# A change to a kernel

A Trainium2 kernel in raw Bass. Each change is traced through the code before it is run; then its result is given, and at the end why.

## The inputs

From the reference program:

~~~python
D_MODEL = 1024
BATCH = 1
SEQ = 256
DEPTH = 2
HEAD_DIM = 64
FOX_HEADS = 4
NSA_HEADS = 6
NSA_KV_HEADS = 2
DSA_HEADS = 6
MIX_WIDTH = (FOX_HEADS + NSA_HEADS + DSA_HEADS) * HEAD_DIM
ROPE_THETA = 10000.0
Q_BLOCK = 128
NSA_Q_BLOCK = 64
CMP_LEN = 32
CMP_STRIDE = 16
CMP_HIDDEN = 2 * HEAD_DIM
SEL_BLOCK = 64
SEL_TOPN = 16
WINDOW = 512
IDX_HEADS = 4
IDX_DIM = 64
DSA_TOPK = 256
N_EXPERTS = 64
N_GROUPS = 8
TOPK_GROUPS = 4
MOE_TOPK = 8
EXPERT_DIM = 256
SHARED_DIM = 256
ROUTED_SCALE = 2.5
MOE_BLOCK = 256
ALPHA = (2 * DEPTH) ** 0.25
BETA = (8 * DEPTH) ** -0.25
LN_EPS = 1e-5
NEG = -1e30
FORCE = 1e6
N_IN = sum(width for _, width in SEGMENTS)
kernel_name = 'hybrid_fox_nsa_dsa_moe_deepnorm'
_drawn_inputs = setup_inputs
def setup_inputs(seed: int = 0) -> dict:
    key = jax.random.key(seed)
    ks = jax.random.split(key, 24)
    def nrm(k, shape, scale):
        return jax.random.normal(k, shape, jnp.float32) * scale
    L = DEPTH
    return {
        'x': nrm(ks[0], (BATCH, SEQ, D_MODEL), 1.0),
        'w_in': nrm(ks[1], (L, D_MODEL, N_IN), D_MODEL ** -0.5),
        'fox_forget_bias': 3.0 + nrm(ks[2], (L, FOX_HEADS), 0.5),
        'cmp_pos_k': nrm(ks[3], (L, CMP_LEN, HEAD_DIM), 0.1),
        'cmp_w1_k': nrm(ks[4], (L, CMP_LEN * HEAD_DIM, CMP_HIDDEN), (CMP_LEN * HEAD_DIM) ** -0.5),
        'cmp_w2_k': nrm(ks[5], (L, CMP_HIDDEN, HEAD_DIM), CMP_HIDDEN ** -0.5),
        'cmp_pos_v': nrm(ks[6], (L, CMP_LEN, HEAD_DIM), 0.1),
        'cmp_w1_v': nrm(ks[7], (L, CMP_LEN * HEAD_DIM, CMP_HIDDEN), (CMP_LEN * HEAD_DIM) ** -0.5),
        'cmp_w2_v': nrm(ks[8], (L, CMP_HIDDEN, HEAD_DIM), CMP_HIDDEN ** -0.5),
        'w_out': nrm(ks[9], (L, MIX_WIDTH, D_MODEL), MIX_WIDTH ** -0.5 * BETA),
        'ln1_g': 1.0 + nrm(ks[10], (L, D_MODEL), 0.01),
        'ln1_b': nrm(ks[11], (L, D_MODEL), 0.01),
        'w_router': nrm(ks[12], (L, D_MODEL, N_EXPERTS), D_MODEL ** -0.5),
        'b_router': nrm(ks[13], (L, N_EXPERTS), 0.01),
        'w_gate': nrm(ks[14], (L, N_EXPERTS, D_MODEL, EXPERT_DIM), D_MODEL ** -0.5),
        'w_up': nrm(ks[15], (L, N_EXPERTS, D_MODEL, EXPERT_DIM), D_MODEL ** -0.5),
        'w_down': nrm(ks[16], (L, N_EXPERTS, EXPERT_DIM, D_MODEL), EXPERT_DIM ** -0.5 * BETA),
        'ws_gate': nrm(ks[17], (L, D_MODEL, SHARED_DIM), D_MODEL ** -0.5),
        'ws_up': nrm(ks[18], (L, D_MODEL, SHARED_DIM), D_MODEL ** -0.5),
        'ws_down': nrm(ks[19], (L, SHARED_DIM, D_MODEL), SHARED_DIM ** -0.5 * BETA),
        'ln2_g': 1.0 + nrm(ks[20], (L, D_MODEL), 0.01),
        'ln2_b': nrm(ks[21], (L, D_MODEL), 0.01),
    }
def setup_inputs(seed=0):
    import zlib
    import numpy as np
    out = dict(_drawn_inputs(seed))
    spreads = {}
    factors = {'cmp_pos_k': 4.265}
    for name, (base, spread) in spreads.items():
        noise = np.random.default_rng([zlib.crc32(name.encode()), seed]).standard_normal(out[name].shape)
        drawn = base * np.exp(spread * noise) if base else spread * noise
        out[name] = jnp.asarray(drawn.astype(out[name].dtype))
    for name, factor in factors.items():
        out[name] = (out[name] * factor).astype(out[name].dtype)
    return out
~~~

## The kernel

This version passes the check below. Parts that the changes do not touch are left out, as marked.

~~~python
import numpy as np
import concourse.bass as bass
from concourse import mybir
from contextlib import ExitStack
F32 = mybir.dt.float32
F32R = mybir.dt.float32r
BF16 = mybir.dt.bfloat16
I32 = mybir.dt.int32
ALU = mybir.AluOpType
ACT = mybir.ActivationFunctionType
AX = mybir.AxisListType.X
P = 128
DEPTH, D, T = 2, 1024, 256
TT = T // P
KD = D // P
HD = 64
FOX, NSA, GRP, DSA, IDX = 4, 6, 2, 6, 4
REP = NSA // GRP
SCALE = HD ** -0.5
PIECE = 256
N_IN_PIECES, N_OUT_PIECES = 11, 4
RING = 5
CMP_LEN, CMP_STRIDE = 32, 16
NC = (T - CMP_LEN) // CMP_STRIDE + 1
CPAIRS = CMP_LEN // 2
TOPK = min(256, T // 4)
NE, EF = 64, 256
# ... lines 28 to 30 left out
SLOTS = 64
ROUNDS = T // SLOTS
EW = KD * 2 * EF + (EF // P) * D
EGU = KD * 2 * EF
# ... lines 35 to 43 left out
T_IQ, T_IK, T_DK, T_FQ, T_FK, T_NQ, T_KS, T_DQ, T_KW = 0, 2, 3, 4, 6, 8, 11, 12, 15
V_W, V_D, V_MISC, V_S, V_F = 0, 128, 192, 218, 346
VCOLS = 602
M_F, M_G, M_W = V_MISC, V_MISC + 4, V_MISC + 22
UNITS = ([("fox", 0, 0), ("fox", 1, 1)]
# ... lines 49 to 57 left out
class Order:
    def __init__(self, eng, sem):
        self.eng, self.sem, self.n = eng, sem, 0
    def mark(self, ins):
        self.n += 1
        ins.then_inc(self.sem, 1)
    def link(self, ins):
        self.mark(ins)
        self.eng.wait_ge(self.sem, self.n)
    def settle(self):
        if self.n:
            self.eng.wait_ge(self.sem, self.n)
    def restart(self):
        self.settle()
        self.eng.sem_clear(self.sem)
        self.n = 0
def build(nc, x, pieces, rows, small, moe_w, ws, router, lnw, consts, out, dbg=None):
    ctx = ExitStack()
    with ctx:
        at = [(nc.sbuf_base + 63) // 64 * 64]
        def place(name, shape, dt=F32, where=None):
            size = int(np.prod(shape[1:])) * (2 if dt == BF16 else 4)
            size = (size + 31) // 32 * 32
            start = at[0] if where is None else where[0]
            t = nc.alloc_sbuf_tensor_at(name, shape, dt, offset=start)
            if where is None:
                at[0] += size
            else:
                where[0] += size
            return t
        ex = [place(f"expert_weights{s}", [P, 2, EW]) for s in range(2)]
        ring_at = at[0]
        piece = [place(f"piece{s}", [P, KD, PIECE]) for s in range(RING)]
        moe_at, ring_end = [ring_at], at[0]
        x_sb = place("x_sb", [P, TT, D])
# ... lines 93 to 101 left out
        probT = place("probT", [P, 2, 3 * P])
        vbuf = place("vbuf", [P, TT, VCOLS])
# ... lines 104 to 125 left out
        ident = place("ident", [P, P])
        identb = place("identb", [P, P], BF16)
        cmask = place("cmask", [P, P], BF16)
        upper = place("upper", [P, TT, T])
        rope_cs = place("rope_cs", [P, 2, TT, HD])
        misc_c = place("misc_c", [P, TT * 16 + TT + SLOTS])
# ... lines 132 to 134 left out
        ones = place("ones", [P, P])
        assert at[0] <= nc.sbuf_usable_end, (at[0], nc.sbuf_usable_end)
        cmask_f = place("cmask_f", [P, P], where=[ring_at])
        wsh = place("shared_weights", [P, EW], where=[shared_at])
        lnp = place("ln_rows", [P, 2, D], where=[ln_at])
# ... lines 140 to 161 stand in the diff
            s = ctx.enter_context(nc.semaphore(name))
            names.append(s)
            return s
        once = ctx.enter_context(nc.semaphore("constants_loaded"))
        stored = ctx.enter_context(nc.semaphore("output_stored"))
        piece_ld = [sem(f"piece_loaded{s}") for s in range(RING)]
        gu_ld = [sem(f"gate_up_loaded{s}") for s in range(2)]
        dn_ld = [sem(f"down_loaded{s}") for s in range(2)]
        small_ld, ln_ld, ws_ld, wr_ld = sem("smalls_loaded"), sem("ln_rows_loaded"), sem("shared_loaded"), sem("router_loaded")
        xt_ps, xt_sb = sem("x_transposed"), sem("xT_ready")
        proj = sem("projected")
        out_dve, out_act = sem("projection_rotated"), sem("projection_copied")
        hq_dve, hq_act = sem("rotated_heads"), sem("plain_heads")
        turned, turned_out = sem("heads_transposed"), sem("heads_in_sbuf")
        dots, dots_out = sem("index_dots"), sem("index_relu")
        dots_free = sem("index_relu_used")
        dmask_ready = sem("dsa_mask_ready")
        misc_rd, gate_exp, gates_ready = sem("misc_ready"), sem("gate_exp"), sem("gates_ready")
        fabs, fln, lf_ready, cum, c_ready = sem("fox_abs"), sem("fox_ln"), sem("fox_log_forget"), sem("fox_cumsum"), sem("fox_rows_ready")
        blk_ready, hid, gelu_u, gelu_e, gelu_ready = sem("cmp_blocks"), sem("cmp_hidden"), sem("gelu_arg"), sem("gelu_exp"), sem("gelu_ready")
        kv_ps, kv_sb = sem("cmp_kv"), sem("cmp_kv_sb")
        sc_ps, sc_sub, sc_exp, pc_ready = sem("cmp_scores"), sem("cmp_shifted"), sem("cmp_exp"), sem("cmp_probs")
        s_ready, m_ready, e_ready, p_ready = sem("scores"), sem("row_max"), sem("exps"), sem("probs")
# ... lines 185 to 198 stand in the diff
        def ps_proj(c, t):
            return bank[(2 * c + t) % 4][:, 0:PIECE]
        def proj_out(c):
            if c in ROPE_PIECES:
                return out_dve, 2 * ROPE_PIECES.index(c) + 1
# ... lines 204 to 225 left out
        with nc.Fori(0, DEPTH) as layer:
            def of(t):
                return t[bass.ds(layer, 1)]
            with nc.Block() as block:
                @block.sync
                def _(sp):
                    sp.dma_start(smalls[:, :], of(small).rearrange("l p c -> p (l c)")).then_inc(small_ld, 16)
                    sp.dma_start(biases[:, :], of(rows)[0].partition_broadcast(P)).then_inc(small_ld, 16)
                    def load_piece(n):
# ... lines 235 to 240 left out
                        sp.dma_start(piece[n % RING][:, :, :],
                                     of(pieces)[0, n].rearrange("p (k c) -> p k c", k=KD)).then_inc(piece_ld[n % RING], 16)
                    def load_pair(s, which, pair):
                        a, b, ld = ((0, EGU, gu_ld), (EGU, EW, dn_ld))[which]
                        sp.dma_start(ex[s][:, :, a:b],
                                     of(moe_w)[0, bass.ds(pair * 2, 2), :, a:b].rearrange("e p c -> p e c")).then_inc(ld[s], 16)
# ... lines 247 to 263 left out
                    with sp.Fori(1, PAIRS // 2) as i:
                        for s in range(2):
                            sp.wait_ge(main.gu, 2 * i + (s - 1))
                            load_pair(s, 0, 2 * i + s)
                            sp.wait_ge(main.dn, 2 * i + (s - 1))
                            load_pair(s, 1, 2 * i + s)
                    sp.wait_ge(main.sc, PAIRS)
                    more = sp.value_load(flag[0:1, 0:1], min_val=0, max_val=1)
                    with sp.If(more > 0):
                        with sp.Fori(0, ROUNDS - 1) as r:
                            with sp.Fori(0, PAIRS) as n:
                                sp.wait_ge(over.sc, r * PAIRS + n + 1)
                                sp.dma_start(ex[0][:, :, :], of(moe_w)[0, bass.ds(n * 2, 2)].rearrange("e p c -> p e c")).then_inc(over_ld, 16)
# ... lines 277 to 280 left out
                def _(pe):
                    def turn_x(first):
                        for g in range(4):
                            t, k0 = g // 2, (g % 2) * 4
                            b = bank[4 + g % 2]
                            if g >= 2:
                                pe.wait_ge(xt_sb, first + g - 1)
                            elif first:
                                pe.wait_ge(ln_done, TT)
                            for j in range(4):
                                mm = pe.transpose(b[:, j * P:(j + 1) * P], x_sb[:, t, (k0 + j) * P:(k0 + j + 1) * P], ident[:, :])
                            mm.then_inc(xt_ps, 1)
                        pe.wait_ge(xt_sb, first + 4)
                    def project(c):
                        pe.wait_ge(piece_ld[c % RING], 16 * (c // RING + 1))
                        for t in range(TT):
# ... lines 297 to 299 left out
                            for k in range(KD):
                                mm = pe.matmul(ps_proj(c, t), xT[:, k, t * P:(t + 1) * P], piece[c % RING][:, k, :],
                                               start=(k == 0), stop=(k == KD - 1))
                            mm.then_inc(proj, 1)
                    turns = [(c, t) for c in TURNED for t in range(TT)]
                    def turn_heads(c):
                        for t in range(TT):
# ... lines 307 to 309 left out
                            if j >= 2:
                                pe.wait_ge(turned_out, j - 1)
                            b, src = bank[4 + j % 2], hq[:, (2 * c + t) % 4, :]
                            for q in range(1 if c == 3 else 2):
# ... lines 314 to 322 stand in the diff
                        return mm
                    def index_dots(i):
                        if i == 0:
                            pe.wait_ge(turned_out, 4)
# ... lines 327 to 329 left out
                    def fox_rows():
                        pe.wait_ge(lf_ready, 1)
                        pe.wait_ge(dots_out, 4)
                        for h in range(FOX):
                            o = bank[6 + h // 2][0:1, (h % 2) * T:(h % 2 + 1) * T]
                            for t in range(TT):
                                mm = pe.matmul(o, fz[:, 3, t * 4 + h:t * 4 + h + 1], upper[:, t, :], start=(t == 0), stop=(t == TT - 1))
                        mm.then_inc(cum, 1)
# ... lines 338 to 358 left out
                    for kv in range(2):
# ... lines 360 to 365 left out
                        for i in range(CPAIRS):
                            mm = pe.matmul(hidden[:, kv * GRP * NC:(kv + 1) * GRP * NC], w1[:, i * P:(i + 1) * P],
                                      blkT[:, kv, i, :, :].rearrange("p g c -> p (g c)"), start=(i == 0), stop=(i == CPAIRS - 1))
                        mm.then_inc(hid, 1)
                    turn_heads(10)
                    def cmp_kv():
# ... lines 372 to 377 left out
                        for g in range(GRP):
                            mm = pe.matmul(bank[7][0:NC, 64 + g * HD:64 + (g + 1) * HD], hv[:, g * NC:(g + 1) * NC], smalls[:, HD:2 * HD], start=True, stop=True)
                        mm.then_inc(kv_ps, 1)
                    def cmp_scores():
                        pe.wait_ge(kv_sb, 2)
                        for t in range(TT):
                            for r in range(REP):
                                for g in range(GRP):
                                    rows_ = slice(g * HD, (g + 1) * HD)
                                    c0 = (t * REP + r) * 16
                                    mm = pe.matmul(bank[6 + g][:, c0:c0 + NC], qkT[rows_, T_NQ + r, t * P:(t + 1) * P], kcT[rows_, 0:NC], start=True, stop=True)
                        mm.then_inc(sc_ps, 1)
                    def scores(u):
                        kind, o, i = UNITS[u]
                        b0, b1 = bank[2 * (u % 2)], bank[2 * (u % 2) + 1]
# ... lines 393 to 401 left out
                        def fox(h, b, q, a, w):
                            c0 = (2 * i + h) * T
# ... lines 404 to 411 left out
                        pair_dots(b0, b1, tq, tk, after).then_inc(s_ready, 1)
                    def values(kind, h, i):
                        c = {"fox": V_F + (2 * i + h) * HD, "slc": V_S + h * HD, "win": V_W + h * HD, "dsa": V_D}[kind]
                        return slice(c, c + HD)
                    def turn_probs(v):
# ... lines 417 to 421 left out
                        if what == "unit":
                            pe.wait_ge(p_ready, u + 1)
                            for h in range(2):
                                for j in range(3):
                                    mm = pe.transpose(bank[4 + h][:, j * P:(j + 1) * P], prob[:, u % 2, h, j * P:(j + 1) * P], ident[:, :])
                        else:
                            pe.wait_ge(pc_ready, 1)
                            for g in range(GRP):
                                for t in range(TT):
                                    mm = pe.transpose(bank[4][0:NC, (g * TT + t) * P:(g * TT + t + 1) * P], pc[:, t, u * GRP + g, 0:NC], ident[:, :])
                        mm.then_inc(pt_ps, 1)
                    def add_values(v):
                        what, u = TURNS[v]
                        pe.wait_ge(pt_sb, v + 1)
                        if what == "unit":
                            kind, o, i = UNITS[u]
                            first, last = kind != "win", kind not in ("slc", "win")
                            if first and o >= 2:
# ... lines 440 to 449 stand in the diff
                                mm = pe.matmul(bank[6 + o % 2][g * HD:(g + 1) * HD, 0:T], vc_sb[0:NC, g, :],
                                               probT[0:NC, :, :].rearrange("p h c -> p (h c)")[:, g * T:(g + 1) * T], start=False, stop=True, skip_group_check=True)
                        mm.then_inc(pv, 1)
                    scores(0)
# ... lines 454 to 456 left out
                    for v, (what, u) in enumerate(TURNS):
# ... lines 458 to 462 left out
                    for n in range(N_OUT_PIECES):
# ... lines 464 to 466 left out
                        for t in range(TT):
                            for k in range(KD):
                                mm = pe.matmul(bank[2 * t + n // 2][:, (n % 2) * PIECE:(n % 2 + 1) * PIECE],
                                               xT[:, k, t * P:(t + 1) * P], piece[m % RING][:, k, :], start=(k == 0), stop=(k == KD - 1))
                        mm.then_inc(mix, 1)
                    turn_x(4)
                    pe.wait_ge(wr_ld, 16)
                    for t in range(TT):
                        for k in range(KD):
                            mm = pe.matmul(bank[6][:, t * NE:(t + 1) * NE], xT[:, k, t * P:(t + 1) * P], wr[:, k, :], start=(k == 0), stop=(k == KD - 1))
                    mm.then_inc(logits, 1)
                    pe.wait_ge(ws_ld, 16)
                    for f in range(4):
                        for k in range(KD):
                            mm = pe.matmul(bank[4 + f // 2][:, (f % 2) * T:(f % 2 + 1) * T], wsh[:, k * 2 * EF + f * P:k * 2 * EF + (f + 1) * P],
                                           xT[:, k, :], start=(k == 0), stop=(k == KD - 1))
                    mm.then_inc(sh_ps, 1)
                    pe.wait_ge(sel_ready, 1)
                    sel0, sel1 = rt[:, 2, 0, :], rt[:, 2, 1, :]
                    pe.matmul(bank[7][:, 0:NE], upper[:, 0, 0:P], sel0, start=True, stop=True)
                    pe.matmul(bank[7][:, NE:2 * NE], upper[:, 0, P:T], sel0, start=True, stop=False)
                    pe.matmul(bank[7][:, NE:2 * NE], upper[:, 1, P:T], sel1, start=False, stop=True)
                    pe.matmul(bank[7][0:1, 2 * NE:3 * NE], ones[:, 0:1], sel0, start=True, stop=False)
                    pe.matmul(bank[7][0:1, 2 * NE:3 * NE], ones[:, 0:1], sel1, start=False, stop=True).then_inc(ranks, 1)
                    pe.wait_ge(sh_h, 1)
                    for t in range(TT):
                        for c in range(2):
                            for f in range(2):
                                mm = pe.matmul(bank[2 * t + c][:, :], shT[:, f, t * P:(t + 1) * P], wsh[:, EGU + f * D + c * 512:EGU + f * D + (c + 1) * 512],
# ... lines 496 to 528 stand in the diff
                        pe.wait_ge(sw.yl, k)
                        pe.wait_ge(sw.hotT, k)
                        for t in range(TT):
                            for c in range(2):
                                for y in (y_hi, y_lo):
                                    mm = pe.matmul(bank[2 * t + c][:, :], hotT[par][:, t * P:(t + 1) * P], y[:, c * 512:(c + 1) * 512],
                                                   start=False, stop=False, skip_group_check=True)
                        mm.then_inc(sw.sc, 1)
                    def step(s, n, i, first=False, last=False):
                        pe.wait_ge(gu_ld[s], 16 * i + 16)
                        gate_up(main, s, ex[s], n + 1)
                        if not last:
                            if not first:
# ... lines 542 to 555 stand in the diff
                    step(0, 0, 0, first=True)
                    with pe.Fori(0, PAIRS // 2 - 1) as i:
                        step(1, 2 * i + 1, i)
                        step(0, 2 * i + 2, i + 1)
                    step(1, PAIRS - 1, PAIRS // 2 - 1, last=True)
                    add_back(main, 1, PAIRS)
                    more = pe.value_load(flag[0:1, 0:1], min_val=0, max_val=1)
                    with pe.If(more > 0):
                        pe.nop().then_inc(over.sc, 1)
                        with pe.Fori(0, ROUNDS - 1) as r:
                            with pe.Fori(0, PAIRS) as n:
                                k = r * PAIRS + n + 1
# ... lines 568 to 573 stand in the diff
                        pe.nop()
                    pe.nop()
                @block.scalar
                def _(act):
                    own = Order(act, act_own)
                    def copy_xT(first):
                        for g in range(4):
                            t, k0 = g // 2, (g % 2) * 4
                            act.wait_ge(xt_ps, first + g + 1)
                            act.copy(xT[:, k0:k0 + 4, t * P:(t + 1) * P], bank[4 + g % 2][:, :].rearrange("p (k c) -> p k c", k=4)).then_inc(xt_sb, 1)
                    def read_plain(c):
                        for t in range(TT):
                            act.wait_ge(proj, 2 * c + t + 1)
                            ps, slot = ps_proj(c, t), (2 * c + t) % 4
                            if c == 2:
                                act.copy(vbuf[:, t, 0:V_S], ps[:, 0:V_S]).then_inc(out_act, 1)
                            elif c == 6:
                                act.copy(vbuf[:, t, V_F:V_F + PIECE], ps).then_inc(out_act, 1)
                            elif c == 3:
                                act.wait_ge(turned, 2 + t + 1)
                                act.copy(hq[:, slot, 0:P], ps[:, 0:P]).then_inc(hq_act, 1)
                                act.copy(vbuf[:, t, V_S:V_S + P], ps[:, P:2 * P]).then_inc(out_act, 1)
                            else:
                                if c == 5:
                                    act.wait_ge(turned, 4 + t + 1)
                                act.copy(hq[:, slot, :], ps).then_inc(hq_act, 1)
# ... lines 600 to 628 left out
                    def misc():
                        own.settle()
                        act.wait_ge(out_act, 2)
                        for t in range(TT):
                            act.activation(gates[:, t, :], vbuf[:, t, M_G:M_G + 18], ACT.Exp, scale=-1.0).then_inc(gate_exp, 1)
# ... lines 634 to 636 left out
                    def fox_rows_out():
                        act.wait_ge(cum, 1)
                        act.wait_ge(proj, 2 * N_IN_PIECES)
                        for b in range(2):
                            o = slice(b * 512, (b + 1) * 512)
                            act.activation(c_rows[0:1, 0, o], bank[6 + b][0:1, :], ACT.Copy, scale=1 / SCALE).then_inc(c_ready, 1)
                            act.activation(c_rows[0:1, 1, o], bank[6 + b][0:1, :], ACT.Copy, scale=-1 / SCALE).then_inc(c_ready, 1)
# ... lines 644 to 662 left out
                    act.activation(hgelu[:, 2, :], hgelu[:, 1, :], ACT.Exp, scale=1.0).then_inc(gelu_e, 1)
                    act.wait_ge(kv_ps, 1)
                    act.copy(kcT[:, 0:NC], bank[7][:, 0:NC]).then_inc(kv_sb, 1)
                    act.copy(vc_sb[0:NC, :, :], bank[7][0:NC, 64:64 + P].rearrange("p (g c) -> p g c", g=GRP)).then_inc(kv_sb, 1)
                    act.wait_ge(sc_sub, 1)
                    act.activation(pc[:, :, :, 0:NC], pc[:, :, :, 0:NC], ACT.Exp, scale=SCALE).then_inc(sc_exp, 1)
# ... lines 669 to 680 left out
                    for v, (what, u) in enumerate(TURNS):
# ... lines 682 to 689 left out
                        else:
                            own.mark(act.copy(probT[0:NC, :, :].rearrange("p h c -> p (h c)")[:, 0:2 * T], bank[4][0:NC, :]))
                        own.settle()
                        act.nop().then_inc(pt_sb, 1)
                        kind, o, _ = UNITS[u] if what == "unit" else ("cmp", 2 + u, 0)
                        if kind in ("fox", "dsa", "cmp"):
                            act.wait_ge(pv, v + 1)
                            act.copy(xT[:, o, :], bank[6 + o % 2][:, 0:T]).then_inc(o_sb, 1)
                    def rstd(first):
                        for t in range(TT):
                            act.wait_ge(ln_var, first + t + 1)
                            own.link(act.activation(ln_s[:, t, 16:17], ln_s[:, t, 15:16], ACT.Ln))
                            act.activation(ln_s[:, t, 17:18], ln_s[:, t, 16:17], ACT.Exp, scale=-0.5).then_inc(ln_rs, 1)
# ... lines 703 to 718 stand in the diff
                    def y_high(sw, par, k):
                        act.wait_ge(sw.dn, k)
                        act.wait_ge(sw.hotT, k)
# ... lines 722 to 728 stand in the diff
                    act.wait_ge(sh_h, 1)
                    read_gathered(main, 0, 1)
                    step(0, 0)
                    with act.Fori(0, PAIRS // 2 - 1) as i:
                        step(1, 2 * i + 1)
                        step(0, 2 * i + 2)
                    step(1, PAIRS - 1, last=True)
                    more = act.value_load(flag[0:1, 0:1], min_val=0, max_val=1)
                    with act.If(more > 0):
                        with act.Fori(0, ROUNDS - 1) as r:
# ... lines 739 to 745 stand in the diff
                    rstd(TT)
                @block.vector
                def _(dve):
                    own = Order(dve, dve_own)
# ... lines 750 to 770 left out
                    def misc():
# ... lines 772 to 784 left out
                        V.tensor_tensor(fz[:, 3, :], fz[:, 0, :], fz[:, 3, :], ALU.subtract).then_inc(lf_ready, 1)
# ... lines 786 to 830 left out
                    def maxima(u):
# ... lines 832 to 837 left out
                        V.tensor_scalar(sm_neg[:, u % 2, :], sm_max[:, u % 2, :], -SCALE, None, ALU.mult).then_inc(m_ready, 1)
                    gv = gates[:, :, :].rearrange("p t (b g r) -> p b r g t", b=3, g=GRP)
                    def normalise(u):
                        kind, o, i = UNITS[u]
# ... lines 842 to 866 left out
                    V.tensor_tensor(ho, hx, he, ALU.mult).then_inc(gelu_ready, 1)
# ... lines 868 to 898 left out
                    def norm(first):
                        for t in range(TT):
# ... lines 901 to 906 left out
                            V.tensor_scalar(ln_s[:, t, 15:16], ln_s[:, t, 13:14], LN_EPS, None, ALU.add).then_inc(ln_var, 1)
                        for t in range(TT):
                            dve.wait_ge(ln_rs, first + t + 1)
                            y0, h, r = ln_s[:, t, 17:18], ln_s[:, t, 18:19], ln_s[:, t, 19:20]
                            own.link(V.tensor_tensor(h, y0, y0, ALU.mult))
                            own.link(V.tensor_tensor(h, h, ln_s[:, t, 15:16], ALU.mult))
                            own.link(V.tensor_scalar(h, h, -0.5, 1.5, ALU.mult, ALU.add))
                            own.link(V.tensor_tensor(r, y0, h, ALU.mult))
                            xx = x_sb[:, t, :]
                            own.link(V.tensor_scalar(xx, xx, ln_s[:, t, 12:13], r, ALU.subtract, ALU.mult))
                            dve.wait_ge(ln_ld, 16 * (2 if first else 1))
                            own.link(V.tensor_tensor(xx, xx, lnp[:, 0, :], ALU.mult))
                            V.tensor_tensor(xx, xx, lnp[:, 1, :], ALU.add).then_inc(ln_done, 1)
                    dve.wait_ge(mix, N_OUT_PIECES)
# ... lines 921 to 928 stand in the diff
                    own.link(V.reciprocal(sg, sg))
                    own.link(V.tensor_tensor(sb, sg, biases[:, FOX:FOX + NE].unsqueeze(1).broadcast_to([P, TT, NE]), ALU.add))
                    for t in range(TT):
                        grp, tk, gm = rsm[:, 0:8], rsm[:, 8:16], rsm[:, 16:24]
                        for g in range(NGRP):
                            own.mark(V.max(gw[:, t, g * 8:(g + 1) * 8], sb[:, t, g * 8:(g + 1) * 8]))
                        own.settle()
                        best = gw[:, t, :].rearrange("p (g c) -> p g c", g=NGRP)
                        own.link(V.tensor_reduce(grp, best[:, :, 0:2], AX, ALU.add))
# ... lines 938 to 945 left out
                        own.link(V.tensor_scalar(rk[:, t, 16:24], gm, -NEG, NEG, ALU.mult, ALU.add))
                        sbg = sb[:, t, :].rearrange("p (g c) -> p g c", g=NGRP)
                        gmb = gm.unsqueeze(2).broadcast_to([P, NGRP, 8])
                        own.link(V.tensor_tensor(sbg, sbg, gmb, ALU.mult))
                        own.link(V.tensor_tensor(sbg, sbg, rk[:, t, 16:24].unsqueeze(2).broadcast_to([P, NGRP, 8]), ALU.add))
# ... lines 951 to 953 left out
                    own.link(V.tensor_tensor(gw, sg, sl, ALU.mult))
                    dve.nop().then_inc(sel_ready, 1)
                    own.link(V.tensor_reduce(rsm[:, 0:TT], gw, AX, ALU.add))
                    own.link(V.reciprocal(rsm[:, 2:2 + TT], rsm[:, 0:TT]))
# ... lines 958 to 964 stand in the diff
                    own.link(V.tensor_scalar(flag[0:1, 0:1], rsm[0:1, 8:9], float(SLOTS) + 0.5, None, ALU.is_gt))
                    dve.nop().then_inc(routed_ready, 1)
                    dve.wait_ge(sh_exp, 1)
                    flat = "p f c -> p (f c)"
                    s_all = shS[:, :, :].rearrange(flat)
                    own.link(V.tensor_scalar(s_all, s_all, 1.0, None, ALU.add))
                    own.link(V.reciprocal(s_all, s_all))
                    own.link(V.tensor_tensor(s_all, s_all, bank[4][:, :], ALU.mult))
# ... lines 973 to 978 stand in the diff
                                ins = V.tensor_scalar(hot[par][:, t, e * SLOTS:(e + 1) * SLOTS], iota1,
                                                      rk[:, t, bass.ds(n * 2 + e, 1)], sl[:, t, bass.ds(n * 2 + e, 1)], ALU.is_equal, ALU.mult)
                                own.mark(ins)
                        own.settle()
                        dve.nop().then_inc(sw.hot, 1)
                    def read_gathered(sw, par, k):
# ... lines 985 to 1005 stand in the diff
                            own.mark(V.scalar_tensor_tensor(y_lo[:, c * 512:(c + 1) * 512], (A, B)[c][:, :], gslot[:, par:par + 1],
                                                            y_hi[:, c * 512:(c + 1) * 512].bitcast(F32), ALU.mult, ALU.subtract))
                        own.settle()
                        dve.nop().then_inc(sw.yl, 1)
                    def step(s, n, first=False, last=False):
                        if not last:
                            one_hot(main, 1 - s, n + 1)
# ... lines 1013 to 1018 stand in the diff
                        y_low(main, s, n + 1)
                        own.restart()
                    own.restart()
                    one_hot(main, 0, 0)
                    read_gathered(main, 0, 1)
                    read_hotT(main, 0)
                    step(0, 0, first=True)
# ... lines 1026 to 1028 left out
                    step(1, PAIRS - 1, last=True)
                    dve.wait_ge(main.sc, PAIRS)
                    own.restart()
                    more = dve.value_load(flag[0:1, 0:1], min_val=0, max_val=1)
                    with dve.If(more > 0):
                        with dve.Fori(0, ROUNDS - 1) as r:
                            own.link(V.tensor_scalar(rk, rk, float(SLOTS), None, ALU.subtract))
                            own.restart()
                            with dve.Fori(0, PAIRS) as n:
                                k = r * PAIRS + n + 1
                                dve.wait_ge(over.sc, k)
                                one_hot(over, 0, n)
# ... lines 1041 to 1046 stand in the diff
                    with dve.Else():
                        dve.nop()
                    norm(TT)
                    own.settle()
            for s in names:
                nc.gpsimd.sem_clear(s)
            nc.all_engine_barrier()
        with nc.Block() as block:
            @block.sync
            def _(sp):
                sp.dma_start(out.rearrange("b (t p) d -> p (b t) d", p=P), x_sb[:, :, :]).then_inc(stored, 16)
                sp.wait_ge(stored, 16)
def shape_constants():
# ... lines 1060 to 1067 left out
    last = np.arange(NC) * CMP_STRIDE + CMP_LEN - 1
# ... lines 1069 to 1102 left out
def lay_out(inputs):
# ... lines 1104 to 1124 left out
    def expert(gate, up, down):
        n = gate.shape[0]
        o = np.empty((n, P, EW), np.float32)
        gu = o[:, :, :EGU].reshape(n, P, KD, 2, EF)
# ... lines 1129 to 1153 left out
~~~

## The check

Each version is built for the chip and then run in the instruction-level simulator with its race detector on. The run must end, and the outputs must be finite and agree with the reference within bounds. A version can fail by a data race, a semaphore race, a deadlock, NaN or inf, wrong values, a read of memory that it has not written, or a refusal by the build. The simulator fills memory that was never written with NaN and refuses most reads of bytes that still belong to an earlier tile. The race detector takes semaphore waits and drains, with what follows from them, as order. Queue order serves between TensorE's matmuls and transposes, except in the row-tile case below; on another engine it does not order a compute instruction's write after an earlier compute instruction's read, whatever the distance. It also counts as data races, when nothing orders them, two engines on one PSUM bank and 32-partition quadrant, reads included; two matmuls from different row tiles of one tiling mode into one bank and quadrant; and two Pool instructions in which different Q7 cores both read or both write the same 16 partitions, the cores being counted from each operand's start partition. A wait on an engine's compute instruction covers its earlier compute instructions. Most reads of SBUF or PSUM bytes last written under another tensor's name are refused, padding included.

## Change 1, to the kernel above

~~~diff
--- before.py
+++ after.py
@@ -140,22 +140,25 @@
         ra = [route_at]
         wr = place("router_w", [P, KD, NE], where=ra)
         rt = place("route", [P, 5, TT, NE], where=[ln_at + 4 * 2 * D + 0])
-        xs = [place(n, [P, TT, D], F32R, where=moe_at) for n in ("x_hi", "x_lo")]
+        xs = [place(f"x_part{j}", [P, TT, D], BF16, where=moe_at) for j in range(3)]
         xgT = [place(f"gathered{s}", [P, KD, P], F32, where=moe_at) for s in range(2)]
         y_hi = place("y_hi", [P, D], F32R, where=moe_at)
         y_lo = place("y_lo", [P, D], F32R, where=moe_at)
-        hot = [place(f"hot{s}", [P, TT, P], F32R, where=moe_at) for s in range(2)]
+        rest = place("x_rest", [P, TT, D], F32, where=[moe_at[0] - 8 * D])
+        hot = [place(f"hot{s}", [P, TT, P], BF16, where=moe_at) for s in range(2)]
         hotT = [place(f"hotT{s}", [P, T], F32R, where=moe_at) for s in range(2)]
-        hT = place("hT", [P, 2, 2, SLOTS], F32, where=moe_at)
-        sig = place("sig", [P, 2, 2 * P], F32, where=moe_at)
+        h_sb = place("h_sb", [P, EF], F32, where=moe_at)
+        hT = place("hT", [P, EF // P, P], F32, where=moe_at)
+        sig = place("sig", [P, EF], F32, where=moe_at)
         assert moe_at[0] <= ring_end
-        gw2 = place("gate_weights", [P, TT, NE, 2], F32R, where=ra)
+        gw2 = place("gate_weights", [P, TT, NE, 3], BF16, where=ra)
+        gwr = place("gate_rest", [P, NE], F32, where=ra)
         gslot = place("gate_slot", [P, 2], F32, where=ra)
         flag = place("overflow", [1, 1], I32, where=ra)
         rsm = place("route_small", [P, 24], F32, where=ra)
         assert ra[0] <= route_at + 4 * 2 * CPAIRS * GRP * NC + 4 * PIECE, ra[0] - route_at
-        shT = place("shared_hT", [P, 2, T], F32, where=[ring_at + 4 * TT * D * 2])
-        shS = place("shared_sig", [P, 2, T], F32, where=[ring_at + 4 * TT * D * 2 + 4 * D])
+        shT = place("shared_hT", [P, 2, T], F32, where=[ring_at + 6 * TT * D])
+        shS = place("shared_sig", [P, 2, T], F32, where=[ring_at + 6 * TT * D + 4 * D])
         bank = [ctx.enter_context(nc.psum_tensor(f"bank{b}", [P, 512], F32)) for b in range(8)]
         names = []
         def sem(name):
@@ -185,14 +188,15 @@
         pt_ps, pt_sb, pv, o_sb = sem("probs_turned"), sem("probsT_ready"), sem("values_added"), sem("heads_out")
         mix = sem("mixed")
         ln_var, ln_rs, ln_done, ln_used = sem("ln_variance"), sem("ln_rstd0"), sem("ln_done"), sem("ln_rows_used")
-        split_hi, split_lo = sem("x_hi_ready"), sem("x_lo_ready")
+        split, split_rest = sem("x_parts_ready"), sem("x_rest_ready")
         logits, lg_exp, sel_ready, ranks, routed_ready = sem("router_logits"), sem("router_exp"), sem("selected"), sem("ranks"), sem("routes_ready")
         sh_ps, sh_exp, sh_h, sh_dn = sem("shared_gate_up"), sem("shared_exp"), sem("shared_h"), sem("shared_down")
         dve_own, act_own, pool_own = sem("vector_order"), sem("scalar_order"), sem("pool_order")
         class Sweep:
             def __init__(self, tag):
                 self.hot, self.gat, self.xg, self.hotT = sem(tag + "hot_ready"), sem(tag + "gathered"), sem(tag + "gathered_sb"), sem(tag + "hotT_ready")
-                self.gu, self.ex, self.h = sem(tag + "gate_up"), sem(tag + "silu_exp"), sem(tag + "h_ready")
+                self.gu, self.ex, self.h = sem(tag + "gate_up"), sem(tag + "sigmoid"), sem(tag + "h_ready")
+                self.ht_ps, self.ht = sem(tag + "h_transposed"), sem(tag + "hT_ready")
                 self.dn, self.yh, self.yl, self.sc = sem(tag + "down"), sem(tag + "y_hi_ready"), sem(tag + "y_lo_ready"), sem(tag + "added_back")
         main, over = Sweep("main_"), Sweep("over_")
         over_ld = sem("over_loaded")
@@ -314,9 +318,9 @@
                                 mm = pe.transpose(b[:, q * P:(q + 1) * P], src[:, q * P:(q + 1) * P], ident[:, :])
                             mm.then_inc(turned, 1)
                     def pair_dots(b0, b1, tq, tk, after, cols=None):
-                        for h, b in ((0, b0), (1, b1)):
-                            r = slice(h * HD, (h + 1) * HD)
-                            for q, (a, w) in enumerate(((0, P), (P, 2 * P))):
+                        for q, (a, w) in enumerate(((0, P), (P, 2 * P))):
+                            for h, b in ((0, b0), (1, b1)):
+                                r = slice(h * HD, (h + 1) * HD)
                                 mm = pe.matmul(b[:, a:a + w], qkT[r, tq, q * P:(q + 1) * P], qkT[r, tk, 0:w], start=True, stop=(after is None))
                                 if after is not None:
                                     mm = after(h, b, q, a, w)
@@ -440,10 +444,11 @@
                                 pe.wait_ge(o_sb, o - 1)
                             if o == 0:
                                 pe.wait_ge(sc_sub, 1)
+                            ob = bank[6 + o % 2]
                             for h in range(2):
-                                ob, r, c = bank[6 + o % 2], slice(h * HD, (h + 1) * HD), values(kind, h, i)
-                                pe.matmul(ob[r, 0:T], vbuf[:, 0, c], probT[:, h, 0:T], start=first, stop=False, skip_group_check=True)
-                                mm = pe.matmul(ob[r, P:T], vbuf[:, 1, c], probT[:, h, T:T + P], start=False, stop=last, skip_group_check=True)
+                                pe.matmul(ob[h * HD:(h + 1) * HD, 0:T], vbuf[:, 0, values(kind, h, i)], probT[:, h, 0:T], start=first, stop=False, skip_group_check=True)
+                            for h in range(2):
+                                mm = pe.matmul(ob[h * HD:(h + 1) * HD, P:T], vbuf[:, 1, values(kind, h, i)], probT[:, h, T:T + P], start=False, stop=last, skip_group_check=True)
                         else:
                             o = 2 + u
                             for g in range(GRP):
@@ -496,33 +501,37 @@
                                                start=(f == 0), stop=False, skip_group_check=True)
                     mm.then_inc(sh_dn, 1)
                     A, B, C, R = bank[4], bank[5], bank[6], bank[7]
+                    R_hot = R[:, 0:P].bitcast(BF16)
                     def gather(sw, par, n, k):
                         pe.wait_ge(sw.hot, k)
                         H = hot[par]
                         for t in range(TT):
-                            pe.transpose(R[:, t * P:(t + 1) * P], H[:, t, :].bitcast(F32), ident[:, :])
-                        for t in range(TT):
-                            pe.matmul(R[:, T:T + 4], H[:, t, :], gw2[:, t, bass.ds(n * 2, 2), :].rearrange("p e h -> p (e h)"), start=(t == 0), stop=(t == TT - 1))
+                            pe.transpose(R_hot[:, t * P:(t + 1) * P], H[:, t, :], identb[:, :])
+                        for t in range(TT):
+                            pe.matmul(R[:, P:P + 6], H[:, t, :], gw2[:, t, bass.ds(n * 2, 2), :].rearrange("p e h -> p (e h)"), start=(t == 0), stop=(t == TT - 1))
                         for d in range(KD):
                             o = (A, B)[d // 4][:, (d % 4) * P:(d % 4 + 1) * P]
-                            for j in range(2 * TT):
-                                mm = pe.matmul(o, xs[j // TT][:, j % TT, d * P:(d + 1) * P], H[:, j % TT, :], start=(j == 0), stop=(j == 2 * TT - 1))
+                            for j in range(3 * TT):
+                                mm = pe.matmul(o, xs[j // TT][:, j % TT, d * P:(d + 1) * P], H[:, j % TT, :], start=(j == 0), stop=(j == 3 * TT - 1))
                         mm.then_inc(sw.gat, 1)
                     def gate_up(sw, par, W, k):
                         pe.wait_ge(sw.xg, 2 * k)
-                        for e in range(2):
-                            for f in range(4):
-                                c0 = (e * 4 + f) * SLOTS
-                                for d in range(KD):
-                                    mm = pe.matmul(C[:, c0:c0 + SLOTS], W[:, e, d * 2 * EF + f * P:d * 2 * EF + (f + 1) * P],
-                                                   xgT[par][:, d, e * SLOTS:(e + 1) * SLOTS], start=(d == 0), stop=(d == KD - 1))
+                        for d in range(KD):
+                            for e in range(2):
+                                mm = pe.matmul(C[e * SLOTS:(e + 1) * SLOTS, :], xgT[par][:, d, e * SLOTS:(e + 1) * SLOTS],
+                                               W[:, e, d * 2 * EF:(d + 1) * 2 * EF], start=(d == 0), stop=(d == KD - 1))
                         mm.then_inc(sw.gu, 1)
+                    def turn_h(sw, k):
+                        pe.wait_ge(sw.h, k)
+                        for f in range(EF // P):
+                            mm = pe.transpose(R[:, T + f * P:T + (f + 1) * P], h_sb[:, f * P:(f + 1) * P], ident[:, :])
+                        mm.then_inc(sw.ht_ps, 1)
                     def down(sw, W, k):
-                        pe.wait_ge(sw.h, k)
+                        pe.wait_ge(sw.ht, k)
                         for c in range(2):
-                            for e in range(2):
-                                for f in range(2):
-                                    mm = pe.matmul((A, B)[c][e * SLOTS:(e + 1) * SLOTS, :], hT[:, e, f, :],
+                            for f in range(2):
+                                for e in range(2):
+                                    mm = pe.matmul((A, B)[c][e * SLOTS:(e + 1) * SLOTS, :], hT[:, f, e * SLOTS:(e + 1) * SLOTS],
                                                    W[:, e, EGU + f * D + c * 512:EGU + f * D + (c + 1) * 512], start=(f == 0), stop=(f == 1))
                         mm.then_inc(sw.dn, 1)
                     def add_back(sw, par, k):
@@ -542,14 +551,14 @@
                                 pe.wait_ge(main.yl, n)
                             pe.wait_ge(main.hotT, n + 1)
                             gather(main, 1 - s, n + 1, n + 2)
+                        turn_h(main, n + 1)
                         if not first:
                             add_back(main, 1 - s, n)
                         pe.wait_ge(dn_ld[s], 16 * i + 16)
                         if not last:
                             pe.wait_ge(main.xg, 2 * (n + 2))
                         down(main, ex[s], n + 1)
-                    pe.wait_ge(split_lo, 1)
-                    pe.wait_ge(split_hi, 1)
+                    pe.wait_ge(split, 3 * TT)
                     pe.wait_ge(sh_h, 1)
                     pe.wait_ge(routed_ready, 1)
                     gather(main, 0, 0, 1)
@@ -568,6 +577,7 @@
                                 gather(over, 0, n, k)
                                 pe.wait_ge(over_ld, 16 * k)
                                 gate_up(over, 0, ex[0], k)
+                                turn_h(over, k)
                                 down(over, ex[0], k)
                                 add_back(over, 0, k)
                     with pe.Else():
@@ -703,16 +713,19 @@
                     rstd(0)
                     copy_xT(4)
                     act.wait_ge(mix, N_OUT_PIECES)
-                    act.copy(xs[0][:, :, :], x_sb[:, :, :]).then_inc(split_hi, 1)
+                    for t in range(TT):
+                        act.copy(xs[0][:, t, :], x_sb[:, t, :]).then_inc(split, 1)
+                    for t in range(TT):
+                        act.wait_ge(split_rest, t + 1)
+                        act.copy(xs[1][:, t, :], rest[:, t, :]).then_inc(split, 1)
                     act.wait_ge(logits, 1)
                     act.activation(rt[:, 0, :, :].rearrange("p t e -> p (t e)"), bank[6][:, 0:TT * NE], ACT.Exp, scale=-1.0).then_inc(lg_exp, 1)
                     act.wait_ge(sh_ps, 1)
                     act.activation(shS[:, :, :].rearrange("p f c -> p (f c)"), bank[4][:, :], ACT.Exp, scale=-1.0).then_inc(sh_exp, 1)
                     A, B, C = bank[4], bank[5], bank[6]
-                    def silu_exp(sw, k):
+                    def sigmoid(sw, k):
                         act.wait_ge(sw.gu, k)
-                        act.activation(sig[:, 0, :].rearrange("p (e c) -> p e c", e=2),
-                                       C[:, :].rearrange("p (e w c) -> p e w c", e=2, w=2)[:, :, 0, :], ACT.Exp, scale=-1.0).then_inc(sw.ex, 1)
+                        act.activation(sig[:, :], C[:, 0:EF], ACT.Sigmoid).then_inc(sw.ex, 1)
                     def read_gathered(sw, par, k):
                         act.wait_ge(sw.gat, k)
                         act.copy(xgT[par][:, 0:4, :], A[:, :].rearrange("p (k c) -> p k c", k=4)).then_inc(sw.xg, 1)
@@ -722,7 +735,7 @@
                         for c in range(2):
                             act.activation(y_hi[:, c * 512:(c + 1) * 512], (A, B)[c][:, :], ACT.Copy, scale=gslot[:, par:par + 1]).then_inc(sw.yh, 1)
                     def step(s, n, last=False):
-                        silu_exp(main, n + 1)
+                        sigmoid(main, n + 1)
                         if not last:
                             read_gathered(main, 1 - s, n + 2)
                         y_high(main, s, n + 1)
@@ -739,7 +752,7 @@
                             with act.Fori(0, PAIRS) as n:
                                 k = r * PAIRS + n + 1
                                 read_gathered(over, 0, k)
-                                silu_exp(over, k)
+                                sigmoid(over, k)
                                 y_high(over, 0, k)
                     with act.Else():
                         act.nop()
@@ -921,8 +934,12 @@
                     norm(0)
                     dve.wait_ge(ln_done, TT)
                     dve.nop().then_inc(ln_used, 1)
-                    dve.wait_ge(split_hi, 1)
-                    V.tensor_tensor(xs[1][:, :, :], x_sb[:, :, :], xs[0][:, :, :].bitcast(F32), ALU.subtract).then_inc(split_lo, 1)
+                    for t in range(TT):
+                        dve.wait_ge(split, t + 1)
+                        V.tensor_tensor(rest[:, t, :], x_sb[:, t, :], xs[0][:, t, :], ALU.subtract).then_inc(split_rest, 1)
+                    for t in range(TT):
+                        dve.wait_ge(split, TT + t + 1)
+                        V.tensor_tensor(xs[2][:, t, :], rest[:, t, :], xs[1][:, t, :], ALU.subtract).then_inc(split, 1)
                     sg, sb, sl, gw, rk = (rt[:, j, :, :] for j in range(5))
                     dve.wait_ge(lg_exp, 1)
                     own.link(V.tensor_scalar(sg, sg, 1.0, None, ALU.add))
@@ -958,7 +975,9 @@
                     for t in range(TT):
                         own.link(V.tensor_scalar(gw[:, t, :], gw[:, t, :], rsm[:, 2 + t:3 + t], ROUTED_SCALE, ALU.mult, ALU.mult))
                         own.link(V.tensor_copy(gw2[:, t, :, 0], gw[:, t, :]))
-                        own.link(V.tensor_tensor(gw2[:, t, :, 1], gw[:, t, :], gw2[:, t, :, 0].bitcast(F32), ALU.subtract))
+                        own.link(V.tensor_tensor(gwr[:, :], gw[:, t, :], gw2[:, t, :, 0], ALU.subtract))
+                        own.link(V.tensor_copy(gw2[:, t, :, 1], gwr[:, :]))
+                        own.link(V.tensor_tensor(gw2[:, t, :, 2], gwr[:, :], gw2[:, t, :, 1], ALU.subtract))
                     dve.wait_ge(ranks, 1)
                     own.link(V.tensor_copy(rk, bank[7][:, 0:TT * NE].rearrange("p (t e) -> p t e", t=TT)))
                     own.link(V.tensor_reduce(rsm[0:1, 8:9], bank[7][0:1, 2 * NE:3 * NE], AX, ALU.max))
@@ -973,6 +992,7 @@
                     V.tensor_tensor(shT[:, :, :].rearrange(flat), s_all, bank[5][:, :], ALU.mult).then_inc(sh_h, 1)
                     dve.wait_ge(sh_h, 1)
                     A, B, C, R = bank[4], bank[5], bank[6], bank[7]
+                    R_hot = R[:, 0:P].bitcast(BF16)
                     def one_hot(sw, par, n):
                         for t in range(TT):
                             for e in range(2):
@@ -985,21 +1005,19 @@
                         dve.wait_ge(sw.gat, k)
                         V.tensor_copy(xgT[par][:, 4:8, :], B[:, :].rearrange("p (k c) -> p k c", k=4)).then_inc(sw.xg, 1)
                     def read_hotT(sw, par):
-                        own.mark(V.tensor_copy(hotT[par][:, :], R[:, 0:T]))
+                        own.mark(V.tensor_copy(hotT[par][:, :], R_hot))
                         for e in range(2):
                             rows_ = slice(e * SLOTS, (e + 1) * SLOTS)
-                            own.mark(V.tensor_reduce(gslot[rows_, par:par + 1], R[rows_, T + 2 * e:T + 2 * e + 2], AX, ALU.add))
+                            own.mark(V.tensor_reduce(gslot[rows_, par:par + 1], R[rows_, P + 3 * e:P + 3 * e + 3], AX, ALU.add))
                         own.settle()
                         dve.nop().then_inc(sw.hotT, 1)
                     def silu(sw, k):
                         dve.wait_ge(sw.ex, k)
-                        cv = C[:, :].rearrange("p (e w c) -> p e w c", e=2, w=2)
-                        s2 = sig[:, 0, :]
-                        sv = s2.rearrange("p (e c) -> p e c", e=2)
-                        own.link(V.tensor_scalar(s2, s2, 1.0, None, ALU.add))
-                        own.link(V.reciprocal(s2, s2))
-                        own.link(V.tensor_tensor(sv, sv, cv[:, :, 0, :], ALU.mult))
-                        V.tensor_tensor(hT[:, :, :, :].rearrange("p e f c -> p e (f c)"), sv, cv[:, :, 1, :], ALU.mult).then_inc(sw.h, 1)
+                        own.link(V.tensor_tensor(sig[:, :], sig[:, :], C[:, 0:EF], ALU.mult))
+                        V.tensor_tensor(h_sb[:, :], sig[:, :], C[:, EF:2 * EF], ALU.mult).then_inc(sw.h, 1)
+                    def read_hT(sw, k):
+                        dve.wait_ge(sw.ht_ps, k)
+                        V.tensor_copy(hT[:, :, :].rearrange("p f c -> p (f c)"), R[:, T:T + EF]).then_inc(sw.ht, 1)
                     def y_low(sw, par, k):
                         for c in range(2):
                             dve.wait_ge(sw.yh, 2 * k + (c - 1))
@@ -1013,6 +1031,8 @@
                         silu(main, n + 1)
                         if not last:
                             read_gathered(main, 1 - s, n + 2)
+                        read_hT(main, n + 1)
+                        if not last:
                             if not first:
                                 dve.wait_ge(main.sc, n)
                             read_hotT(main, 1 - s)
@@ -1041,6 +1061,7 @@
                                 read_gathered(over, 0, k)
                                 read_hotT(over, 0)
                                 silu(over, k)
+                                read_hT(over, k)
                                 y_low(over, 0, k)
                                 own.restart()
                         dve.wait_ge(over.sc, (ROUNDS - 1) * PAIRS + 1)
~~~

### Trace

1. The hunks in order.
   - SBUF layout: `xs` becomes three bf16 parts. `rest` overlays `y_hi`/`y_lo`. `hot` and `gw2` become bf16. `h_sb`, a new `hT`, `sig` and `gwr` are placed, and `shT`/`shS` move.
   - Semaphores: `split`, `split_rest`, `ht_ps` and `ht` are added. `split_hi` and `split_lo` go.
   - `pair_dots` and the unit branch of `add_values` change loop order.
   - Bank 7 holds bf16 hot transposes, six weight columns and the h transposes. `gate_up` fills bank 6 with tokens on partitions. `turn_h` is new, and `down` waits on `ht`.
   - PE waits `split` for `3 * TT`.
   - ACT writes `xs[0]` and `xs[1]` per t, and uses Sigmoid.
   - DVE writes `rest` and `xs[2]`, three weight parts, a shorter silu and `read_hT`.
   - The overflow sweep gets `turn_h` and `read_hT`.

2. Layout in bytes per partition.
   - The x parts take 3 * 2 * 1024 * 2 = 12288, and the two `xgT` take 8192, ending at 20480.
   - `y_hi` and `y_lo` end at 28672. `rest` starts at 28672 - 8192 = 20480 and takes 8192, exactly over both.
   - The two `hot` take 1024, the two `hotT` 2048, and `h_sb`, `hT` and `sig` 1024 each, ending at 34816. The ring is 5 * 8192 = 40960, so the assertion holds.
   - `shT` starts at 12288 and `shS` at 16384, at the starts of `xgT[0]` and `xgT[1]`. The first gather follows the shared down matmuls on PE, and the copies into `xgT` wait `gat`, so that reuse is ordered.
   - In the route area `gw2` falls from 1024 to 768 and `gwr` adds 256. The total is unchanged.

3. Could `y_hi` overwrite `rest` while it is read? `y_high` waits `sw.dn`. PE reaches `down` only after `pe.wait_ge(split, 3 * TT)`, which is 6. There are exactly six increments: four on ACT and two on DVE. Six therefore covers all reads of `rest`, and `y_lo` follows through `yh`. The overlay closes.

4. Does `pair_dots` collide? Head 0 writes `b0` and head 1 writes `b1`, different banks. `after` still follows its own dot before the next `start=True` in that bank. Its body is partly left out, but its place after each dot is kept. In `add_values`, head 0 covers partitions 0-63 and head 1 covers 64-127. The start of head 1 clears only its own two quadrants, so it leaves head 0's bits set, as the Trainium skill's PSUM page states for zero regions per bank and quadrant.

5. Now the `split` protocol. ACT issues `act.copy(xs[0][:, t, :], x_sb[:, t, :]).then_inc(split, 1)` for t = 0, 1. It then issues `act.wait_ge(split_rest, t + 1)` and `act.copy(xs[1][:, t, :], rest[:, t, :]).then_inc(split, 1)`. DVE's first loop waits `split` for 1 and 2. No DVE increment exists yet, and ACT's queue is FIFO, so these two values mean `xs[0]` parts 0 and 1. `xs[1][0]` can only add a third after them. The first loop closes.

6. DVE's second loop is `dve.wait_ge(split, TT + t + 1)` and then a subtraction with `.then_inc(split, 1)`.
   - At t = 0 it waits for 3. The increments possible by then are `xs[0][0]`, `xs[0][1]`, `xs[1][0]` and `xs[1][1]`, in ACT order. Three implies `xs[1][0]` is complete.
   - The subtraction for `xs[2][0]` then raises the same semaphore.
   - At t = 1 it waits for 4. Is the fourth increment always that of `xs[1][1]`?

7. Testing that question. ACT's copy into `xs[1][:, 1, :]` needs `split_rest` at 2, which DVE gave in its first loop, so this copy and DVE's `xs[2][0]` subtraction are both free to run. Nothing printed makes one wait for the other. If ACT lands first, 4 means `xs[1][1]`. If DVE lands first, 2 + 1 + 1 = 4 comes from `xs[2][0]`, and DVE reads `xs[1][:, 1, :]` while ACT may still be writing it. No other wait stands between them: `split_rest` orders only DVE to ACT, and the next `dve.wait_ge(lg_exp, 1)` comes after the read. The wait for 4 can be met by increments of two unordered engines. The unordered read and write of `xs[1]` part 1 is its consequence.

8. Bank 7 in the main sweep. bf16 transposes fill words 0-127 of `R`, weights use 128-133 and h uses 256-511. Could `turn_h` write bank 7 while DVE reads it? For n = 0, DVE runs silu, `read_gathered` on bank 5, then `read_hT` after `ht_ps` = 1, then `read_hotT`. PE next writes bank 7 only after `hotT` = 2. A middle step n repeats this with n + 1 and n + 2. The last has no gather. In the overflow sweep `read_hotT` precedes silu, and `turn_h` waits `h`. These accesses stay separated.

9. Buffer reuse of the h path. `h_sb` is rewritten after DVE saw `ht_ps` of the previous pair. `hT` is rewritten after `yh`, which follows `dn`. `sig` and bank 6 are rewritten after PE saw `xg` from DVE's `read_gathered`, placed after silu. In `gate_up` each e has its own two quadrants of bank 6, so the interleaved groups keep their bits. `hT` is [128, 2, 128], and the slice by e yields K = 128, M = 64. All close.

10. Operand checks. `H` and `xs` are both bf16 and so are `H` and `gw2`. The hot transposes write bf16, two aligned elements per word with an even count. The PSUM page of the Trainium skill allows transposes in the input dtype. DVE only reads that bank, so no narrow engine write arises.

11. Weighing. The layout, bank 7 and the h chain are ordered. The fault is the shared semaphore `split`: its wait for 4 on DVE can be satisfied by DVE's own increment rather than ACT's. The ambiguous wait precedes the racing read, and the detector's rule for waits that different increments can meet applies whatever the timing. The forecast is a semaphore race, with a data race on `x_part1` as the alternative report.

Verdict before the run: it fails with a semaphore race (chance of passing: 5 in 100).

### Result

The version failed with a semaphore race.

~~~text
SemaphoreRace: DVE (I-2846) waits for semaphore $160 x_parts_ready >= 4, which can be met by DVE (I-2844) (incremented it to 4) and also by Activation (I-2184) (incremented it to 5): on hardware the wait may pass after either.
~~~

## Trying a fix

Step 7 found it. DVE's wait I-2846 for `x_parts_ready >= 4` can be met by DVE's own `xs[2]` subtraction I-2844, raising it to 4, while Activation's I-2184, the `xs[1]` copy at t = 1, raises it to 5. Separate counts per writing engine would cure it.

~~~diff
--- before.py
+++ after.py
@@ -559,5 +559,6 @@
                             pe.wait_ge(main.xg, 2 * (n + 2))
                         down(main, ex[s], n + 1)
-                    pe.wait_ge(split, 3 * TT)
+                    pe.wait_ge(split, 2 * TT)
+                    pe.wait_ge(split_rest, 2 * TT)
                     pe.wait_ge(sh_h, 1)
                     pe.wait_ge(routed_ready, 1)
@@ -940,5 +941,5 @@
                     for t in range(TT):
                         dve.wait_ge(split, TT + t + 1)
-                        V.tensor_tensor(xs[2][:, t, :], rest[:, t, :], xs[1][:, t, :], ALU.subtract).then_inc(split, 1)
+                        V.tensor_tensor(xs[2][:, t, :], rest[:, t, :], xs[1][:, t, :], ALU.subtract).then_inc(split_rest, 1)
                     sg, sb, sl, gw, rk = (rt[:, j, :, :] for j in range(5))
                     dve.wait_ge(lg_exp, 1)
~~~

`split` now counts only the four ACT copies, so DVE's wait for 4 means `xs[1]` at t = 1. `split_rest` counts only four DVE subtractions; its last two follow the two that ACT's waits count. PE waits for 4 on both, covering all parts and all reads of `rest` before `y_hi` reuses it. No semaphore or space is added. The main risk is a later fault in the Sigmoid or bank 7 path that this stop hid. Chance of passing: 87 in 100.

The patched version passed the check.

The pass confirms that `split`, now raised by ACT alone, and `split_rest`, raised by DVE alone, order the x parts; the Sigmoid and bank 7 paths, named as the risk, passed too, in a version not run on a chip. The patch cures the fault and adds no order between the two instructions whose increments raced: DVE's `xs[2]` subtraction at t = 0 may still overlap ACT's `xs[1]` copy at t = 1, and PE waits for the same six increments as before and for the two that mark `rest` written, eight in all.

## Why change 1 failed

The rule, which the check applies, for increments of equal size, all 1 here: an increment that a wait for at least a count did not count is safe only when ordered after the wait or after the increments that the wait counted. DVE's increment for `xs[2]` part 0 is ordered neither way against ACT's for `xs[1]` part 1. Before the change, `split_hi` was raised by ACT alone and `split_lo` by DVE alone, once each in a layer.

A chip could be harmed: the engines run independently, so the subtraction may read `xs[1][:, 1, :]` before ACT has written it, giving a wrong `xs[2]` part.

The trace in hindsight. The forecast was right, and step 7 decided it with "2 + 1 + 1 = 4 comes from `xs[2][0]`". The last clause of step 3, "`y_lo` follows through `yh`", holds by `dve.wait_ge(sw.yh, 2 * k + (c - 1))`. The pass of the patched version bears out, in the simulator, the layout of step 2, the `rest` overlay, bank 7 in step 8 and the h buffers in step 9. Step 4 leans on left-out lines for the body of `after`. The data race on `x_part1` that step 11 names has the same cause and is gone too.

To carry over. When one semaphore counts increments from two engines and any engine waits on it at an intermediate value, list for each value which increments can supply it. A total that needs all of them, like PE's 6, is safe. A partial count is safe where each increment left out is ordered after the wait or after the increments counted, as for DVE's waits for 1, 2 and 3 here, but not for its wait for 4.
